# A change to a kernel

A Trainium2 kernel in Tile. Each change is traced through the code before it is run; then its result is given, and at the end why.

## The inputs

From the reference program:

~~~python
D_MODEL = 1024
BATCH = 1
SEQ = 1024
DEPTH = 2
MIX_WIDTH = D_MODEL
ATTN_WIDTH = MIX_WIDTH // 2
POOL_WIDTH = MIX_WIDTH - ATTN_WIDTH
HEAD_DIM = 64
N_HEADS = ATTN_WIDTH // HEAD_DIM
N_KV_HEADS = 2
GROUP = N_HEADS // N_KV_HEADS
KV_WIDTH = N_KV_HEADS * HEAD_DIM
WINDOW = 128
BLOCK = 128
ROT_DIM = HEAD_DIM // 4
ROPE_THETA = 500000.0
POOL_WINDOWS = (2, 4, 8, 16)
N_POOL_GROUPS = len(POOL_WINDOWS)
POOL_GROUP_WIDTH = POOL_WIDTH // N_POOL_GROUPS
IN_WIDTH = ATTN_WIDTH + 2 * KV_WIDTH + POOL_WIDTH
D_FF = ((int(np.ceil(8 * D_MODEL / 3)) + 255) // 256) * 256
N_MOD = 6
EPS = 1e-6
NEG_INF = -1e30
kernel_name = "hybrid_swa_sink_pool_swiglu_block"
_drawn_inputs = setup_inputs
def setup_inputs(seed: int = 0) -> dict:
    key = jax.random.key(seed)
    ks = jax.random.split(key, 20)
    f32 = jnp.float32
    def nrm(k, shape, scale):
        return jax.random.normal(k, shape, f32) * scale
    x = jax.random.normal(ks[0], (BATCH, SEQ, D_MODEL), f32)
    c = jax.random.normal(ks[1], (BATCH, D_MODEL), f32)
    offsets = jax.random.randint(ks[2], (BATCH, 1), 0, 4096, dtype=jnp.int32)
    positions = (offsets + jnp.arange(SEQ, dtype=jnp.int32)[None, :]).astype(jnp.int32)
    return {
        "x": x,
        "c": c,
        "positions": positions,
        "ada_w": nrm(ks[3], (DEPTH, D_MODEL, N_MOD * D_MODEL), D_MODEL ** -0.5),
        "ada_b": nrm(ks[4], (DEPTH, N_MOD * D_MODEL), 0.02),
        "w_in": nrm(ks[5], (DEPTH, D_MODEL, IN_WIDTH), D_MODEL ** -0.5),
        "b_in": nrm(ks[6], (DEPTH, IN_WIDTH), 0.02),
        "sinks": nrm(ks[7], (DEPTH, N_HEADS), 1.0),
        "pool_w": nrm(ks[8], (DEPTH, N_POOL_GROUPS, POOL_GROUP_WIDTH, POOL_GROUP_WIDTH), POOL_GROUP_WIDTH ** -0.5),
        "pool_scale": 1.0 + nrm(ks[9], (DEPTH, POOL_WIDTH), 0.1),
        "w_out": nrm(ks[10], (DEPTH, MIX_WIDTH, D_MODEL), MIX_WIDTH ** -0.5),
        "w_gate": nrm(ks[11], (DEPTH, D_MODEL, D_FF), D_MODEL ** -0.5),
        "w_up": nrm(ks[12], (DEPTH, D_MODEL, D_FF), D_MODEL ** -0.5),
        "w_down": nrm(ks[13], (DEPTH, D_FF, D_MODEL), D_FF ** -0.5),
        "g_pre_mix": 1.0 + nrm(ks[14], (DEPTH, D_MODEL), 0.02),
        "g_post_mix": 1.0 + nrm(ks[15], (DEPTH, D_MODEL), 0.02),
        "g_pre_ffn": 1.0 + nrm(ks[16], (DEPTH, D_MODEL), 0.02),
        "g_post_ffn": 1.0 + nrm(ks[17], (DEPTH, D_MODEL), 0.02),
    }
def setup_inputs(seed=0):
    import zlib
    import numpy as np
    out = dict(_drawn_inputs(seed))
    spreads = {}
    factors = {'b_in': 4.744,
     'sinks': 8.0,
     'g_pre_mix': 4.015,
     'g_post_mix': 3.755,
     'g_pre_ffn': 3.639,
     'g_post_ffn': 4.664}
    for name, (base, spread) in spreads.items():
        noise = np.random.default_rng([zlib.crc32(name.encode()), seed]).standard_normal(out[name].shape)
        drawn = base * np.exp(spread * noise) if base else spread * noise
        out[name] = __import__('jax').numpy.asarray(drawn.astype(out[name].dtype))
    for name, factor in factors.items():
        out[name] = (out[name] * factor).astype(out[name].dtype)
    return out
~~~

## The kernel

This version passes the check below. Parts that the changes do not touch are left out, as marked.

~~~python
import math
from contextlib import ExitStack
import numpy as np
import concourse.bass as bass
import concourse.tile as tile
from concourse import mybir
from concourse.masks import make_identity
from concourse._compat import with_exitstack
F32 = mybir.dt.float32
F32R = mybir.dt.float32r
BF16 = mybir.dt.bfloat16
I32 = mybir.dt.int32
AF = mybir.ActivationFunctionType
ALU = mybir.AluOpType
PSUM = bass.MemoryType.PSUM
DRAM = bass.MemoryType.DRAM
P = 128
S = 1024
D = 1024
DEPTH = 2
NH = 8
NKV = 2
GRP = NH // NKV
HD = 64
ATT = NH * HD
KVW = NKV * HD
QK = ATT + KVW
QKV = ATT + 2 * KVW
POOLW = D - ATT
INW = QKV + POOLW
DFF = 2816
NFF = DFF // P
NPAIR = NFF // 2
KD = D // P
T = 512
NT = T // P
NHALF = S // T
WINDOWS = (2, 4, 8, 16)
HALO = 16
EPS = 1e-6
THETA = 500000.0
ROT = HD // 4
RH = ROT // 2
NEG = -1e30
SCALE = HD ** -0.5
RSQRT_MAGIC = 1597463007.0
ROUND_MAGIC = 12582912.0
def two_pi_parts():
    parts, rest = [], 2.0 * math.pi
    for _ in range(6):
        step = 2.0 ** (math.floor(math.log2(rest)) - 5)
        part = math.floor(rest / step) * step
        parts.append(part)
        rest -= part
    parts.append(float(np.float32(rest)))
    return parts
# ... lines 57 to 79 left out
):
    nc = tc.nc
    const = ctx.enter_context(tc.tile_pool(name="const", bufs=1))
    sb = ctx.enter_context(tc.tile_pool(name="sb", bufs=1))
    ps = ctx.enter_context(tc.tile_pool(name="ps", bufs=1, space=PSUM))
    dr = ctx.enter_context(tc.tile_pool(name="dr", bufs=1, space=DRAM))
    SHARED = dict(
        hT=8, fn=4, raw=2, hi=3, lo=3, sa=2, sb=2, ar=2, ada=1, ph=3,
        junk=1, st=12, rs=8, ss=4, halo=8, G=1, rows=1, cols=2, colp=4, sk=2,
    )
    REGIONS = dict(
        mix=dict(cfa=2, cfb=2, qkv=6, bqkv=1, uT=4, pt=2, vz=5, rt=1, qT=1, pth=2, pwh=1, pwl=1),
        up=dict(t2=8, t1=8, t3=8, b22=8, t4=8),
        down=dict(one_b21=1, two_b21=5, one_b12=1, two_b12=5, one_b22=1, two_b22=5, bh=5, bl=2),
    )
    now = {}
    def region(name):
        if "pool" in now:
            now.pop("pool").release()
        if name:
            now.update(name=name, pool=tc.alloc_tile_pool(name=name, bufs=1, reuse_waits="tile"))
    def t_(tag, shape, dt=F32):
        if tag in SHARED:
            return sb.tile(shape, dt, tag=tag, name=tag, bufs=SHARED[tag])
        return now["pool"].tile(shape, dt, tag=tag, name=tag, bufs=REGIONS[now["name"]][tag])
    WIDE = dict(raw=2048, hi=1024, lo=1024)
    def part(tag, n=512):
        tile_, used = now.get(tag, (None, WIDE[tag]))
        if used + n > WIDE[tag]:
            tile_, used = t_(tag, [P, WIDE[tag]], F32 if tag == "raw" else F32R), 0
        now[tag] = (tile_, used + n)
        return tile_[:, used : used + n]
    region("mix")
    def acc_bank():
        return ps.tile([P, 512], F32, tag="acc", name="acc", bufs=4)
    def msc_bank():
        return ps.tile([P, 512], F32, tag="msc", name="msc", bufs=3)
    eye = t_("G", [P, D])[:, :P]
    make_identity(nc, eye)
    ident_r = const.tile([P, P], F32R, name="ident")
# ... lines 120 to 123 left out
    ones_r = const.tile([P, 1], F32R, name="ones_r")
# ... lines 125 to 129 left out
    picks = const.tile([P, 7], F32R, name="picks")
    nc.vector.tensor_copy(picks, pick_row)
    mask = const.tile([P, 2, 2 * P], F32, name="mask")
# ... lines 133 to 144 left out
    tpos = const.tile([P, HALO], I32, name="tpos")
    nc.gpsimd.iota(tpos, pattern=[[1, HALO]], base=1, channel_multiplier=0)
    rcnt = const.tile([P, len(WINDOWS), HALO], F32, name="rcnt")
# ... lines 148 to 150 left out
    c_raw = const.tile([P, KD], F32, name="c_raw")
    nc.sync.dma_start(c_raw, c[0].rearrange("(p j) -> p j", j=KD))
    c_act = const.tile([P, KD], F32, name="c_act")
    nc.scalar.activation(c_act, c_raw, AF.Silu)
    NB = S // P
    pos_i = const.tile([P, NB], I32, name="pos_i")
    nc.gpsimd.dma_start(pos_i, positions[0].rearrange("(t p) -> p t", p=P))
    cos_t = const.tile([P, NB, RH], F32, name="cos_t")
    sin_t = const.tile([P, NB, RH], F32, name="sin_t")
    ang = t_("pt", [P, NB, RH])
    turns = t_("pt", [P, NB, RH])
    pos_f = const.tile([P, NB], F32, name="pos_f")
    inv_freq = (THETA ** (-np.arange(0, ROT, 2) / ROT)).astype(np.float32)
    def rotary_tables(prev):
        after(nc.vector.tensor_copy(pos_f, pos_i), prev)
        for i in range(RH):
            nc.vector.tensor_scalar(ang[:, :, i], pos_f, float(inv_freq[i]), None, op0=ALU.mult)
        nc.vector.tensor_scalar(turns, ang, 1.0 / (2.0 * math.pi), None, op0=ALU.mult)
        nc.vector.tensor_scalar(turns, turns, ROUND_MAGIC, None, op0=ALU.add)
        nc.vector.tensor_scalar(turns, turns, ROUND_MAGIC, None, op0=ALU.subtract)
        for part in two_pi_parts():
            nc.vector.scalar_tensor_tensor(ang, turns, -part, ang, op0=ALU.mult, op1=ALU.add)
        nc.vector.tensor_scalar(ang, ang, math.pi, -math.pi, op0=ALU.min, op1=ALU.max)
        nc.scalar.activation(sin_t, ang, AF.Sin)
        nc.vector.scalar_tensor_tensor(cos_t, ang, -1.0, ang, op0=ALU.mult, op1=ALU.max)
        nc.vector.tensor_scalar(cos_t, cos_t, -1.0, math.pi / 2.0, op0=ALU.mult, op1=ALU.add)
        nc.scalar.activation(cos_t, cos_t, AF.Sin)
    def split(hi, lo, src):
        nc.scalar.activation(hi, src, AF.Copy)
        nc.vector.tensor_sub(lo, src, hi.bitcast(F32))
    def weight(*srcs):
        raw = part("raw")
        for psl, view, src in srcs:
            dst = raw[psl]
            if view:
                dst = dst.rearrange("p (a b) -> p a b", a=view)
            nc.sync.dma_start(dst, src)
        hi, lo = part("hi"), part("lo")
        split(hi, lo, raw)
        return hi, lo
    def after(ins, prev):
        tc.add_manual_dep(
            ins.ins, prev.ins.name,
            mybir.DependencyInfo(mybir.DependencyClass.NoSync, mybir.DependencyReason.DATA),
            reason="order on the same engine",
        )
    ALLP = slice(0, P)
    tiles = [slice(t * P, (t + 1) * P) for t in range(NT)]
    def mm3(dst, lh, ll, rh, rl, first, last, prev=None):
        ins = nc.tensor.matmul(dst, lh, rh, start=first, stop=False)
        if prev is not None:
            after(ins, prev)
        nc.tensor.matmul(dst, lh, rl, start=False, stop=False)
        return nc.tensor.matmul(dst, ll, rh, start=False, stop=last)
    def rsqrt_mean(ss, n):
        a = t_("rs", [P, 8])[:, :n]
        y = t_("rs", [P, 8])[:, :n]
        z = t_("rs", [P, 8])[:, :n]
        nc.vector.tensor_scalar(a, ss, 1.0 / D, EPS, op0=ALU.mult, op1=ALU.add)
        nc.vector.tensor_scalar(
            y.bitcast(I32), a.bitcast(I32), -0.5, RSQRT_MAGIC, op0=ALU.mult, op1=ALU.add
        )
        for _ in range(3):
            nc.vector.scalar_tensor_tensor(z, y, -0.5, a, op0=ALU.mult, op1=ALU.mult)
            nc.vector.tensor_mul(z, z, y)
            nc.vector.scalar_tensor_tensor(y, z, 1.5, y, op0=ALU.add, op1=ALU.mult)
        return y
    def ada_sum(l, n0, got):
        src = ada_w[l].rearrange("(p j) n -> p j n", j=KD)
        acc, ws = None, []
        for j in range(0, KD + 2, 2):
            for i, w in enumerate(ws, j - 2):
                if i == 0:
                    acc = t_("ada", [P, 512])
                    nc.vector.tensor_scalar(acc, w, c_act[:, 0:1], None, op0=ALU.mult)
                else:
                    nc.vector.scalar_tensor_tensor(
                        acc, w, c_act[:, i : i + 1], acc, op0=ALU.mult, op1=ALU.add
                    )
            ws = []
            if j < KD:
                for i in (j, j + 1):
                    w = t_("ar", [P, 512])
                    nc.sync.dma_start(w, src[:, i, n0 : n0 + 512])
                    ws.append(w)
                yield
        got += [t_("ph", [P, 512], F32R), t_("ph", [P, 512], F32R)]
        split(*got, acc)
        yield
    NROW = 6 * KD + 2 * KD + 4 + 4
    def load_cols(l):
        rows = t_("rows", [P, P])[:NROW]
        r = 0
        for src, n in (
            (ada_b[l], 6 * KD), (g_pre_mix[l], KD), (g_pre_ffn[l], KD),
            (pool_scale[l], 4), (b_in[l, QKV:INW], 4),
        ):
            (nc.sync if l else nc.scalar).dma_start(rows[r : r + n, :], src.rearrange("(r p) -> r p", p=P))
            r += n
        bank = msc_bank()
        nc.tensor.transpose(bank[:, :NROW], rows, ident[:NROW, :NROW])
        cols = t_("cols", [P, NROW])
        nc.vector.tensor_copy(cols, bank[:, :NROW])
        return cols
    CW = 2 * P
    def ada_first_load(n0):
        src = ada_w[0].rearrange("(p j) n -> p j n", j=KD)
        tags = {0: ("cfa",) * 2, 1: ("cfb",) * 2, 2: ("sa", "sa", "sb", "sb"), 3: ("cfa",) * 2}[n0 // CW]
        nj = KD // len(tags)
        ws = []
        for i, tag in enumerate(tags):
            w = t_(tag, [P, nj, 2, CW])
            for m, part in enumerate((1, 0)):
                c0 = part * D + n0
                nc.sync.dma_start(w[:, :, m, :], src[:, i * nj : (i + 1) * nj, c0 : c0 + CW])
            ws += [w[:, j].rearrange("p m n -> p (m n)") for j in range(nj)]
        return ws
    def ada_first_sum(ws):
        acc = t_("ar", [P, 512])
        last = nc.vector.tensor_scalar(acc, ws[0], c_act[:, 0:1], None, op0=ALU.mult)
        for j in range(1, KD):
            last = nc.vector.scalar_tensor_tensor(acc, ws[j], c_act[:, j : j + 1], acc, op0=ALU.mult, op1=ALU.add)
        return acc, last
    def ada_first_row(ws):
        bank = msc_bank()
        for j in range(KD):
            nc.tensor.matmul(bank[0:1, :], c_act[:, j : j + 1], ws[j], start=j == 0, stop=j == KD - 1)
        row = t_("ar", [P, 512])[0:1]
        nc.scalar.activation(row, bank[0:1, :], AF.Copy)
        return row
    def ada_first_ab(n0, acc, cols, ab):
        bank = msc_bank()
        for i in range(4):
            nc.tensor.matmul(
                bank[:, i : i + 1], acc[:, i * P : (i + 1) * P], ones[: acc.shape[0], 0:1], start=True, stop=True
            )
        o = slice(n0 // P, n0 // P + 2)
        for m, part in enumerate((1, 0)):
            k0 = part * KD + n0 // P
            nc.vector.tensor_add(ab[:, m, o], bank[:, 2 * m : 2 * m + 2], cols[:, k0 : k0 + 2])
        ada_scale(ab, 0, o, cols)
    def ada_scale(ab, sub, o, cols):
        g0 = 6 * KD + sub * KD
        nc.vector.scalar_tensor_tensor(
            ab[:, 0, o], ab[:, 0, o], 1.0, cols[:, g0 + o.start : g0 + o.stop], op0=ALU.add, op1=ALU.mult
        )
    def ada_pair(l, sub, cols, ab):
        held = {}
        def close(r, hi, lo):
            if r == 0:
                held["bank"] = msc_bank()
            dst, pick = held["bank"][0:4, :], picks[:, 3 - r : 7 - r]
            nc.tensor.matmul(dst, pick, hi, start=r == 0, stop=False)
            nc.tensor.matmul(dst, pick, lo, start=False, stop=r == 3)
            if r < 3:
                return
            rows = t_("ar", [P, 512])[0:4]
            nc.scalar.activation(rows, dst, AF.Copy)
            bank = msc_bank()
            for i in range(4):
                nc.tensor.transpose(bank[:, 4 * i : 4 * i + 4], rows[:, i * P : (i + 1) * P], ident[0:4, 0:4])
            tv = bank[:, 0:16].rearrange("p (i m o) -> p m o i", i=4, m=2)
            for m in range(2):
                k0 = (3 * sub + 1 - m) * KD
                nc.vector.tensor_add(
                    ab[:, m, :].rearrange("p (o i) -> p o i", o=2), tv[:, m],
                    cols[:, k0 : k0 + KD].rearrange("p (o i) -> p o i", o=2),
                )
            ada_scale(ab, sub, slice(0, KD), cols)
        return [
            (l, (3 * sub + 1 - r // 2) * D + r % 2 * 512, lambda hi, lo, r=r: close(r, hi, lo))
# ... lines 322 to 324 left out
    def ada_gate(l, sub):
        gates[l, sub] = row = dr.tile([1, D], F32, tag="gate", name="gate", bufs=2 * DEPTH)
        def close(half, hi, lo):
            n0 = (3 * sub + 2) * D + half * 512
            o = slice(half * 512, half * 512 + 512)
            gb = t_("ar", [P, 512])[0:1]
            gg = t_("ar", [P, 512])[0:1]
            nc.sync.dma_start(gb, ada_b[l : l + 1, n0 : n0 + 512])
            nc.sync.dma_start(gg, (g_post_ffn if sub else g_post_mix)[l : l + 1, o])
            bank = msc_bank()
            nc.tensor.matmul(bank[0:1, :], picks[:, 3:4], hi, start=True, stop=False)
# ... lines 336 to 340 left out
            (l, (3 * sub + 2) * D + half * 512, lambda hi, lo, half=half: close(half, hi, lo))
            for half in range(2)
        ]
    def load_gate(l, sub):
        G = t_("G", [P, D])
        nc.sync.dma_start(G, gates[l, sub].to_broadcast([P, D]))
        return G
    ADA = KD // 2 + 1
    def ada_stream(jobs):
        for l, n0, close in jobs:
            got = []
            yield from ada_sum(l, n0, got)
            close(*got)
    spill, normed = {}, {}
    for h in range(NHALF):
        spill[h] = x[0, h * T : (h + 1) * T, :]
    def square_sum(ss, t, i, src):
        junk = t_("junk", [P, 512], BF16)
        nc.scalar.activation(
            junk, src, AF.Square, accum_out=ss[:, 2 * t + i : 2 * t + i + 1]
        )
    def inv_rms(ss):
        n = ss.shape[1] // 2
        sm = t_("rs", [P, 8])
        nc.vector.tensor_reduce(
            sm[:, :n], ss.rearrange("p (t i) -> p t i", i=2), axis=mybir.AxisListType.X, op=ALU.add
        )
        return rsqrt_mean(sm[:, :n], n)
    def stats(xs):
        ss = t_("rs", [P, 8])
        for t in range(NT):
            for i in range(2):
                square_sum(ss, t, i, xs[t][:, i * 512 : (i + 1) * 512])
        return inv_rms(ss)
    def normalise(h, xs, rstd, keep=False):
        dst = None if keep else dr.tile([T, D], F32, tag=f"n{h}", name=f"n{h}", bufs=2)
        for t in range(NT):
            if t % 2 == 0:
                last = nc.vector.tensor_scalar(xs[t], xs[t], rstd[:, t : t + 1], None, op0=ALU.mult)
            else:
                nc.scalar.activation(xs[t], xs[t], AF.Copy, scale=rstd[:, t : t + 1])
            if not keep:
                nc.sync.dma_start(dst[t * P : (t + 1) * P, :], xs[t])
        normed[h] = dst
        return last
    def pre_norm_raw(h, k, ab, prev=None, xs=None, hf=None):
        if xs is None:
            xk = part("raw").rearrange("p (t n) -> p t n", t=NT)
            nc.sync.dma_start(
                xk, normed[h].rearrange("(t p) n -> p t n", p=P)[:, :, k * P : (k + 1) * P]
            )
            src = [xk[:, t, :] for t in range(NT)]
        else:
            src = [xt[:, k * P : (k + 1) * P] for xt in xs]
        bank = msc_bank()
        for t in range(NT):
            ins = nc.tensor.transpose(bank[:, t * P : (t + 1) * P], src[t], ident)
            if prev is not None:
                after(ins, prev)
        hf = part("raw") if hf is None else hf
        scale, shift = ab[:, 0, k : k + 1], ab[:, 1, k : k + 1]
        nc.scalar.activation(hf, bank, AF.Identity, bias=shift, scale=scale)
        return hf
    def pre_norm_piece(h, k, ab, prev=None, xs=None, keep=None, hf=None):
        hf = pre_norm_raw(h, k, ab, prev, xs, hf)
        if keep is not None:
            nc.sync.dma_start(keep, hf)
        both = t_("hT", [P, 2 * T], F32R)
        hi, lo = both[:, 0:T], both[:, T : 2 * T]
        split(hi, lo, hf)
        return hi, lo
    def load_residual(h, tag="cfa"):
        xs = []
        for t in range(NT):
            if t % 2 == 0:
                big = t_(tag, [P, 4, T]).rearrange("p (t i) n -> p t (i n)", t=2)
            nc.sync.dma_start(big[:, t % 2, :], spill[h][t * P : (t + 1) * P, :])
            xs.append(big[:, t % 2, :])
        return xs
    def post_norm(h, fn, ss, xs):
        rstd = inv_rms(ss)
        yield
        new = dr.tile([T, D], F32, tag=f"x{h}", name=f"x{h}", bufs=2)
        sq = t_("rs", [P, 8])
        for t in range(NT):
            for i in range(2):
                cs = slice(i * 512, (i + 1) * 512)
                nc.vector.scalar_tensor_tensor(
                    fn[t][:, cs], fn[t][:, cs], rstd[:, t : t + 1], xs[t][:, cs], op0=ALU.mult, op1=ALU.add
                )
                square_sum(sq, t, i, fn[t][:, cs])
            nc.sync.dma_start(new[t * P : (t + 1) * P, :], fn[t])
            yield
        spill[h] = new
        normalise(h, fn, inv_rms(sq), True)
        yield
    def scaled_add(fn, rstd, G, xt):
        nc.vector.scalar_tensor_tensor(fn, fn, rstd, G, op0=ALU.mult, op1=ALU.mult)
        nc.vector.tensor_add(fn, fn, xt)
    def post_ffn(h, fn, ss, G, keep):
        rstd = inv_rms(ss)
        new = dr.tile([T, D], F32, tag=f"x{h}", name=f"x{h}", bufs=2)
        sq = t_("rs", [P, 8])
        for t in range(NT):
            rows = slice(t * P, (t + 1) * P)
            for i in range(2):
                cs = slice(i * 512, (i + 1) * 512)
                xt = t_("ar", [P, 512])
                nc.sync.dma_start(xt, spill[h][rows, cs])
                scaled_add(fn[t][:, cs], rstd[:, t : t + 1], G[:, cs], xt)
# ... lines 451 to 453 left out
        spill[h] = new
        normalise(h, fn, inv_rms(sq), keep)
        yield
    def finish(h, t, fn, ss, G, xt=None):
        rstd = inv_rms(ss[:, 2 * t : 2 * t + 2])
        rows = slice(t * P, (t + 1) * P)
        for i in range(2):
            cs = slice(i * 512, (i + 1) * 512)
            if xt is None:
                x_ = t_("ar", [P, 512])
                nc.sync.dma_start(x_, spill[h][rows, cs])
                scaled_add(fn[t][:, cs], rstd, G[:, cs], x_)
            else:
                nc.vector.scalar_tensor_tensor(
                    fn[t][:, cs], fn[t][:, cs], rstd, xt[:, cs], op0=ALU.mult, op1=ALU.add
                )
            nc.sync.dma_start(out[0, h * T + rows.start : h * T + rows.stop, cs], fn[t][:, cs])
    def natural_proj(fn, left, wsrc, ss, G):
        K = len(left)
        for nh in range(2):
            cs = slice(nh * 512, (nh + 1) * 512)
            banks = [acc_bank() for _ in range(NT)]
            for k in range(K):
                wh, wl = weight(*wsrc(k, nh))
                lh, ll = part("hi"), part("lo")
                split(lh, ll, left[k])
                for t in range(NT):
                    mm3(banks[t], lh[:, tiles[t]], ll[:, tiles[t]], wh, wl, k == 0, k == K - 1)
                yield
            for t in range(NT):
                square_sum(ss, t, nh, banks[t])
                nc.vector.tensor_mul(fn[t][:, cs], banks[t], G[:, cs])
    def run(stream, steps=0, *others):
        others = [[o, n, 0] for o, n in others]
        i = 0
        for _ in stream:
            i += 1
            for o in others:
                while o[2] * steps < o[1] * i:
                    o[2] += 1
                    next(o[0], None)
    def drain(stream):
        for _ in stream:
            pass
    vz_zero = const.tile([P, HD], F32, name="vz_zero")
    nc.vector.memset(vz_zero, 0.0)
    halos = {}
    attn = {}
    def kv_pass(l, hT, par, qkvs, pairs=None):
        if pairs:
            dsts = [pairs[t // 2][:, t % 2 * 256 : t % 2 * 256 + 256] for t in range(NT)]
        else:
            dsts = [acc_bank()[:, :256] for _ in range(NT)]
        def rows(k):
            return weight(
                (ALLP, 2, w_in[l, k * P : (k + 2) * P, ATT:QKV].rearrange("(a p) n -> p a n", p=P))
            )
# ... lines 511 to 514 left out
        for k in range(KD):
            if k % 2 == 0:
                (wh, wl), ahead = ahead or rows(k), None
            elif pairs and k + 1 < KD:
                ahead = rows(k + 1)
            cs = slice(k % 2 * 256, k % 2 * 256 + 256)
            hi, lo = hT[k]
            for t in range(NT):
                first, second = pairs and t % 2 == 0, pairs and t % 2 == 1
                other = mm3(
                    dsts[t], hi[:, tiles[t]], lo[:, tiles[t]], wh[:, cs], wl[:, cs],
                    k == 0 and not second, k == KD - 1 and not first,
                    other if second and k in (0, KD - 1) else None,
                )
            if k % 2 == 1:
                yield
        for t in range(NT):
            nc.vector.tensor_add(qkvs[t][:, ATT:QKV], dsts[t], par["bq"][:, ATT:QKV])
    def q_pass(l, hT, par, qkvs, first=False):
        banks = [acc_bank() for _ in range(NT)]
        def rows(k):
            return weight((ALLP, None, w_in[l, k * P : (k + 1) * P, 0:ATT]))
# ... lines 537 to 540 left out
        for k in range(KD):
            wh, wl = ahead or rows(k)
            ahead = rows(k + 1) if first and k + 1 < KD else None
            hi, lo = hT[k]
            for t in range(NT):
                mm3(banks[t], hi[:, tiles[t]], lo[:, tiles[t]], wh, wl, k == 0, k == KD - 1)
            yield
        for t in range(NT):
            nc.vector.tensor_add(qkvs[t][:, 0:ATT], banks[t], par["bq"][:, 0:ATT])
    def u_pass(l, h, hT, cols, uts, piece_read):
        banks = [acc_bank() for _ in range(4)]
        for k in range(KD):
            wh, wl = weight((ALLP, None, w_in[l, k * P : (k + 1) * P, QKV:INW]))
            for g in range(4):
                sl = slice(g * P, (g + 1) * P)
                ins = mm3(banks[g], wh[:, sl], wl[:, sl], *hT[k], k == 0, k == KD - 1)
            piece_read(k, ins)
            yield
        for g in range(4):
            ut = t_("uT", [P, HALO + T])
            c0 = 6 * KD + 2 * KD + 4 + g
            nc.scalar.activation(ut[:, HALO:], banks[g], AF.Identity, bias=cols[:, c0 : c0 + 1])
            if h == 0:
                nc.gpsimd.memset(ut[:, 0:HALO], 0.0)
                halo = t_("halo", [P, HALO])
                nc.gpsimd.tensor_copy(halo, ut[:, T : T + HALO])
                halos[g] = halo
            else:
                nc.gpsimd.tensor_copy(ut[:, 0:HALO], halos[g])
            uts.append(ut)
    def att_rotary(blk, qkv):
        rot = qkv[:, 0:QK].rearrange("p (n d) -> p n d", d=HD)
# ... lines 573 to 600 left out
        hi, lo = stk[:, :, 0:4:3, :], stk[:, :, 1:3, :]
# ... lines 602 to 604 left out
        bank = msc_bank()
# ... lines 606 to 628 left out
        bank = msc_bank()
# ... lines 630 to 639 left out
        bank = msc_bank()
# ... lines 641 to 673 left out
    def att_probs(s):
        bank = msc_bank()
        for ck in range(2):
            for ii in range(2):
                i = 2 * ck + ii
                nc.tensor.transpose(
                    bank[:, i * P : (i + 1) * P], s[:, ii, ck * P : (ck + 1) * P], ident
                )
        ph = t_("pth", [P, 512], F32R)
        pl = t_("ph", [P, 512], F32R)
        split(ph, pl, bank)
        return ph, pl
    def att_values(blk, n, u, probs, cat, t):
        if n == 0 and u == 0:
            attn["pv"] = ps.tile([P, 512], F32, tag="pv", name="pv", bufs=1)
# ... lines 689 to 707 left out
    ATT_STEPS = NT * NKV * 4 + 3
    def attention(h, qkvs, nsink, cat):
        NG = NT * NKV
        prev, late = None, []
        def flush():
            while late:
                att_values(*late.pop(0))
# ... lines 715 to 742 left out
    POOL_STEPS = len(WINDOWS)
    def pool_mix(l, h, uts, cols, cat):
        raw = part("raw")
# ... lines 746 to 777 left out
        def wsrc(i, nh):
            k = order[i]
            cs = slice(nh * 512, (nh + 1) * 512)
            if k < GRP:
                return (
                    (slice(0, HD), None, w_out[l, k * HD : (k + 1) * HD, cs]),
                    (slice(HD, P), None, w_out[l, (GRP + k) * HD : (GRP + k + 1) * HD, cs]),
                )
            return ((ALLP, None, w_out[l, k * P : (k + 1) * P, cs]),)
# ... lines 787 to 789 left out
    HK = KD // 2
    B11, B12, B21, B22, T1, T2, T3, T4 = "b11", "b12", "b21", "b22", "t1", "t2", "t3", "t4"
    LEFTS = ("a11", "a12", "a22", "s1", "s2", "s3", "s4")
    def up_right():
        return {
            name: [
                [t_(name, [P, T], F32R) for _ in range(2)] for _ in range(HK)
            ]
            for name in (T2, T1, T3, B22, T4)
        }
# ... lines 800 to 812 left out
    def double(hi, lo, right):
        banks = [acc_bank() for _ in range(2)]
        for m, bank in enumerate(banks):
            for k in range(HK):
                sl = slice((m * HK + k) * P, (m * HK + k + 1) * P)
                mm3(bank, hi[:, sl], lo[:, sl], *right[k], k == 0, k == HK - 1)
        return banks
    def up_rows(w, l, kh, c0, c1):
        return w[l, kh * HK * P : (kh + 1) * HK * P, c0 * P : c1 * P].rearrange("(a p) n -> p a n", p=P)
    def halves_of(pair):
        return pair[:, 0:512], pair[:, 512:1024]
    def gated(dst, g, u):
        nc.scalar.activation(g, g, AF.Silu)
        nc.vector.tensor_mul(dst, g, u)
    def up_firsts(l, pairs, ops, kept, xs):
        jobs = [(p, kh) for p in pairs for kh in range(2)]
        def operand(p, kh):
            raw, hi, lo = part("raw", 1024), part("hi", 1024), part("lo", 1024)
            for half, w in zip(halves_of(raw), (w_gate, w_up)):
                nc.sync.dma_start(half.rearrange("p (a b) -> p a b", b=P), up_rows(w, l, kh, 2 * p, 2 * p + 1))
            split(hi, lo, raw)
            return hi, lo
# ... lines 835 to 855 left out
    def up_pair(l, p, ops, kept, xs):
# ... lines 857 to 861 left out
        X, C, U, E = (t_(tag, [P, D]) for tag in ("fn", "sa", "fn", "sb"))
# ... lines 863 to 866 left out
        def times(src, right):
            hi, lo = part("hi", 1024), part("lo", 1024)
            split(*(d.rearrange("p (a b) -> p a b", b=P) for d in (hi, lo)), src)
            return double(hi, lo, ops[right])
        def added(dst, banks, src):
            for m, bank in enumerate(banks):
                nc.vector.tensor_add(halves_of(dst)[m], bank, halves_of(src)[m])
        def keep(name, src):
            nc.sync.dma_start(kept[name][:, p, :], src)
        if xs is None:
            bank = times(a11, B11)
            for m in range(2):
# ... lines 879 to 882 left out
            gated(c0, c0, c1)
            keep("a11", c0)
            yield
        nc.vector.tensor_add(a21, a21, a22)
        nc.vector.tensor_sub(a11, a21, a11)
        bank = times(a11, T2)
# ... lines 889 to 892 left out
        bank = times(a11, T3)
        added(U, bank, X)
        yield
        bank = times(a21, T1)
        added(E, bank, U)
        added(X, bank, X)
        gated(e0, e0, e1)
        keep("a22", e0)
        yield
        bank = times(a12, B22)
        added(X, bank, X)
        gated(x0, x0, x1)
        nc.vector.tensor_add(e1, x0, e0)
        keep("s1", e1)
        nc.vector.tensor_sub(x1, e1, c0)
        keep("s2", x1)
        nc.vector.tensor_sub(x0, c0, x0)
        keep("s3", x0)
        yield
        bank = times(a22, T4)
        added(U, bank, U)
        gated(u0, u0, u1)
        keep("a12", u0)
        nc.vector.tensor_sub(u1, u0, x1)
        keep("s4", u1)
        yield
    DOWN_GROUPS = [(0, 1)] + [(p, p + 2) for p in range(1, NPAIR, 2)]
    def down_loads(l):
        wd = {name: [] for name in (B11, B21, B12, B22)}
        rows = w_down[l].rearrange("(q o p) n -> o p q n", o=2, p=P)
        def load(name, g):
            odd, dh = int(name[1]) - 1, int(name[2]) - 1
            p0, p1 = DOWN_GROUPS[g]
            tag = "hT" if name == B11 else ("one_" if p1 == 1 else "two_") + name
            w = t_(tag, [P, p1 - p0, 512])
            nc.sync.dma_start(w, rows[odd][:, p0:p1, dh * 512 : (dh + 1) * 512])
            wd[name].append(w)
        return wd, load
    def down(l, wd, load, kept, fn, ended, last):
        (c11, c12), (c21, c22) = [[[c[:, i * 512 : (i + 1) * 512] for c in fn[h]] for i in range(2)] for h in range(2)]
        b11, b21, b12, b22 = (wd[n] for n in (B11, B21, B12, B22))
        def combine(dst, a, b):
            def sums(g):
                nc.vector.tensor_sub(dst[g], a[g], b[g])
                return dst[g]
            return sums
        def add(dst, a, b):
            nc.vector.tensor_add(dst, a, b)
        def copy(dst, src):
            nc.scalar.activation(dst, src, AF.Copy)
        def e1(t, bank):
            copy(c21[t], bank)
        def e2(t, bank):
            add(c11[t], bank, c21[t])
        def e5(t, bank):
            copy(c22[t], bank)
        def e6(t, bank):
            add(c21[t], bank, c21[t])
            add(c22[t], c22[t], c21[t])
        def e3(t, bank):
            add(c12[t], bank, c22[t])
        def e7(t, bank):
            add(c22[t], bank, c22[t])
            add(c21[t], bank, c21[t])
        def e4(t, bank):
            add(c21[t], bank, c21[t])
        jobs = [
            ("p1", "a11", b11.__getitem__, e1), ("p2", "a12", b21.__getitem__, e2),
# ... lines 961 to 965 left out
        def left_of(a, p0, p1, c0, c1):
            n, w = p1 - p0, c1 - c0
            raw, lh, ll = (
                part(tag, 2 * w).rearrange("p (i n) -> p i n", n=w)[:, :n, :] for tag in ("raw", "hi", "lo")
            )
            nc.sync.dma_start(raw, kept[a][:, p0:p1, c0:c1])
            split(lh, ll, raw)
            return lh, ll
        def products(name, g, lh, ll, rights, banks, ts, evict):
            p0, p1 = DOWN_GROUPS[g]
            n = p1 - p0
            whole = g in (1, len(DOWN_GROUPS) - 1)
            for some in [range(n)] if whole else [(i,) for i in range(n)]:
                for t in ts:
                    sl = tiles[t - ts[0]]
                    for i in some:
                        mm3(
                            banks[t], lh[:, i, sl], ll[:, i, sl], *rights[i],
                            p0 + i == 0, p0 + i == NPAIR - 1,
                        )
                    if p1 == NPAIR and some[-1] == n - 1:
                        evict(t, banks[t])
                        ended(name, t)
        ahead = {"p1": B21, "p2": B12, "p5": B22}
        count = [0]
        for name, a, right, evict in jobs[:-1]:
            banks = [acc_bank() for _ in range(NT)]
            for g, (p0, p1) in enumerate(DOWN_GROUPS):
                n = p1 - p0
# ... lines 995 to 997 left out
                for i in range(n):
                    rights.append((t_("bh", [P, 512], F32R), t_("ph" if count[0] % 5 < 3 else "bl", [P, 512], F32R)))
                    count[0] += 1
                    split(*rights[i], src[:, i, :])
                if name in ahead:
                    load(ahead[name], g)
                if name == "p7":
                    right4(g)
                products(name, g, lh, ll, rights, banks, range(NT), evict)
                for _ in range(n):
                    yield
        name, a, _, evict = jobs[-1]
        kept4 = []
        for ts in ((0, 1), (2, 3)) if last else (range(NT),):
            banks = {t: acc_bank() for t in ts}
            for g, (p0, p1) in enumerate(DOWN_GROUPS):
                n = p1 - p0
                lh, ll = left_of(a, p0, p1, ts[0] * P, (ts[-1] + 1) * P)
                if len(kept4) == g:
                    tag = "one_" if p1 == 1 else "two_"
                    pair = [t_(tag + b, [P, n, 512], F32R) for b in (B12, B22)]
                    split(*pair, b21[g])
                    kept4.append([[r[:, i, :] for r in pair] for i in range(n)])
                products(name, g, lh, ll, kept4[g], banks, ts, evict)
                for _ in range(n):
                    yield
    state = {}
    def layer_cols(l):
        return dict(cols=load_cols(l), abm=t_("colp", [P, 2, KD]), abf=t_("colp", [P, 2, KD]))
    def layer_rows(l, d):
        bq = t_("bqkv", [P, QKV])
        eng = nc.sync
        eng.dma_start(bq, b_in[l : l + 1, 0:QKV].to_broadcast([P, QKV]))
        sk = t_("sk", [P, NH])
        eng.dma_start(sk, sinks[l : l + 1, :].to_broadcast([P, NH]))
        nc.vector.tensor_scalar(sk, sk, -1.0, None, op0=ALU.mult)
        d["bq"], d["nsink"] = bq, sk
    par = layer_cols(0)
    xs = []
    for t in range(NT):
        xt = t_("fn", [P, D])
        nc.sync.dma_start(xt, spill[0][t * P : (t + 1) * P, :])
        xs.append(xt)
    wss = [ada_first_load(0)]
    hts = {0: []}
    qkvs0 = [t_("qkv", [P, QKV]) for _ in range(NT)]
    queries0 = q_pass(0, hts[0], par, qkvs0, True)
    pv = ps.tile([P, 512], F32, tag="pv", name="pv", bufs=1)
    keys0 = kv_pass(0, hts[0], par, qkvs0, (pv, msc_bank()))
    acc = ada_first_row(wss[0])
    normalise(0, xs, stats(xs), True)
    next(queries0)
    next(keys0)
    wss.append(ada_first_load(CW))
    NB0 = D // CW
    def first_pieces(b):
        ada_first_ab(b * CW, acc, par["cols"], par["abm"])
        for k in (2 * b, 2 * b + 1):
            hf = t_("uT", [P, HALO + T])[:, :T]
            hts[0].append(pre_norm_piece(0, k, par["abm"], None, xs, None, hf))
    first_pieces(0)
    for b in range(NB0):
        if b + 1 < NB0:
            acc, last = ada_first_sum(wss[b + 1])
        next(queries0)
        if b + 2 < NB0:
            wss.append(ada_first_load((b + 2) * CW))
        elif b + 2 == NB0:
            layer_rows(0, par)
        else:
            xs1 = load_residual(1, "cfb")
        next(queries0)
        if b + 1 < NB0:
            first_pieces(b + 1)
        next(keys0)
    normalise(1, xs1, stats(xs1))
    rotary_tables(last)
    def ada_jobs(l):
        return ada_stream(ada_gate(l, 0) + ada_pair(l, 1, par["cols"], par["abf"]))
    FIRST = (3, 6)
    for l in range(DEPTH):
        cols = par["cols"]
        if l:
            region("mix")
            layer_rows(l, par)
        pieces = {}
        def piece_read(k, ins):
            pieces[k] = pre_norm_piece(1, k, par["abm"], ins)
        qkvs = {h: [] for h in range(NHALF)}
        uts = {h: [] for h in range(NHALF)}
        cats = {}
        qkvs[0] = [t_("qkv", [P, QKV]) for _ in range(NT)] if l else qkvs0
        def dense0():
            yield from q_pass(l, hts[0], par, qkvs[0]) if l else queries0
            yield from kv_pass(l, hts[0], par, qkvs[0]) if l else keys0
        side = ada_jobs(l)
        run(dense0(), 12 if l else 4, (side, 2 if l else 1))
        cats[0] = (t_("cfa", [P, 4, T]), t_("cfa", [P, 4, T]))
        qkvs[1] = [t_("qkv", [P, QKV]) for _ in range(NT)]
        att = attention(0, qkvs[0], par["nsink"], cats[0][0])
        def dense():
            yield from u_pass(l, 0, hts[0], cols, uts[0], piece_read)
            yield from kv_pass(l, pieces, par, qkvs[1])
            yield from q_pass(l, pieces, par, qkvs[1])
        def pool0():
            for _ in range(KD):
                yield
            yield from pool_mix(l, 0, uts[0], cols, cats[0][1])
        run(dense(), 2 * KD + 4, (att, ATT_STEPS + 2), (pool0(), 2 * KD + 4), (side, 16))
        drain(att)
        cats[1] = (t_("cfb", [P, 4, T]), t_("cfb", [P, 4, T]))
        G = load_gate(l, 0)
        fn, ss, out0 = mix_out(l, cats[0], G)
        att = attention(1, qkvs[1], par["nsink"], cats[1][0])
        run(out0, 2 * KD, (side, 4 * ADA), (att, 16))
        drain(side)
        drain(post_norm(0, fn, ss, load_residual(0)))
        run(u_pass(l, 1, pieces, cols, uts[1], lambda k, ins: None), KD, (att, 10))
        pool = pool_mix(l, 1, uts[1], cols, cats[1][1])
        kept0 = dr.tile([KD, P, T], F32, tag="h0", name="h0", bufs=DEPTH)
        hts0 = [pre_norm_piece(0, k, par["abf"], None, fn, kept0[k]) for k in range(KD)]
        ops = {B11: hts0[:HK], B21: hts0[HK:]}
        kept = {
            n: dr.tile([P, NPAIR, 512], F32, tag=f"keep{n}", name=f"keep{n}", bufs=DEPTH) for n in LEFTS
        }
        firsts_x = dr.tile([sum(FIRST), P, 1024], F32, tag="firsts", name="firsts", bufs=DEPTH)
# ... lines 1124 to 1129 left out
        drain(pool)
        xs = load_residual(1)
        fn, ss, out1 = mix_out(l, cats[1], G)
        for i, _ in enumerate(out1, 1):
            if i == 2 * KD:
                next(firsts[1])
        def second_norm():
            yield from post_norm(1, fn, ss, xs)
            region("up")
            ops.update(up_right())
            for k in range(HK):
                f0, f1 = (
                    pre_norm_raw(1, kk, par["abf"], None, fn, part_)
                    for kk, part_ in zip((k, k + HK), halves_of(t_("sa", [P, 2 * T])))
                )
                up_sums(k, f0, f1, kept0, ops)
                yield
# ... lines 1147 to 1150 left out
        if l + 1 < DEPTH:
            nxt = layer_cols(l + 1)
            jobs = ada_pair(l + 1, 0, nxt["cols"], nxt["abm"])
        side = ada_stream(ada_gate(l, 1))
        wd, load = down_loads(l)
        def ups():
            for p in range(NPAIR):
                for i, _ in enumerate(up_pair(l, p, ops, kept, firsts_x if p < sum(FIRST) else None)):
                    if p == NPAIR - 1 and i == 1:
                        for g in range(len(DOWN_GROUPS)):
                            load(B11, g)
                    yield
        run(ups(), 5 * NPAIR + 2 * (NPAIR - sum(FIRST)), (side, 2 * ADA + 4))
        drain(side)
        G = load_gate(l, 1)
        side = ada_stream(jobs)
        region("down")
        fn = [[t_(tag, [P, D]) for _ in range(NT)] for tag in ("fn",)]
        fn.append([t_(tag, [P, D]) for tag in ("sa", "sa", "sb", "sb")])
        ss = [t_("ss", [P, 8]) for _ in range(NHALF)]
        tail = []
        def ended(name, t):
            if name == "p2":
                square_sum(ss[0], t, 0, fn[0][t][:, 0:512])
            elif name == "p3":
                square_sum(ss[0], t, 1, fn[0][t][:, 512:D])
            elif name == "p7":
                square_sum(ss[1], t, 1, fn[1][t][:, 512:D])
                if not nxt:
                    nc.vector.tensor_mul(fn[1][t][:, 512:D], fn[1][t][:, 512:D], G[:, 512:D])
            elif name == "p4":
                square_sum(ss[1], t, 0, fn[1][t][:, 0:512])
                if not nxt:
                    nc.vector.tensor_mul(fn[1][t][:, 0:512], fn[1][t][:, 0:512], G[:, 0:512])
                    finish(1, t, fn[1], ss[1], G, tail[t])
        hts = {0: []}
        def between():
            for _ in range(5 * NPAIR):
                yield
            if not nxt:
                for t in range(NT):
                    xt = t_("hT", [P, D])
                    nc.sync.dma_start(xt, spill[1][t * P : (t + 1) * P, :])
                    tail.append(xt)
                    finish(0, t, fn[0], ss[0], G)
                    yield
                return
            yield from post_ffn(0, fn[0], ss[0], G, True)
            for k in range(KD):
                hts[0].append(pre_norm_piece(0, k, nxt["abm"], None, fn[0], None, t_("ada", [P, T])))
                yield
        run(
# ... lines 1203 to 1205 left out
        if nxt:
            drain(post_ffn(1, fn[1], ss[1], G, False))
            par = nxt
    region(None)
_INS = [
# ... lines 1211 to 1213 left out
_OUTS = [((1, S, D), "float32")]
def build(arrays):
    import concourse.bacc as _bacc
    nc = _bacc.Bacc("TRN2", target_bir_lowering=False, num_devices=1)
    args = []
    for name in _INS:
        a = arrays[f"in_{name}_dram"]
        args.append(
            nc.dram_tensor(f"in_{name}_dram", a.shape, mybir.dt.from_np(a.dtype), kind="ExternalInput").ap()
        )
    for i, (shape, dtype) in enumerate(_OUTS):
        dt = mybir.dt.from_np(np.dtype(dtype))
        args.append(nc.dram_tensor(f"out_{i}_dram", shape, dt, kind="ExternalOutput").ap())
    with tile.TileContext(nc) as tc:
        hybrid_decoder_kernel(tc, *args)
    return nc
def kernel(**inputs):
    from concourse.bass_utils import run_bass_kernel_spmd as _run
    arrays = {f"in_{name}_dram": np.ascontiguousarray(inputs[name]) for name in _INS}
    nc = build(arrays)
    r = _run(nc, [arrays], core_ids=[0])
    return r.results[0]["out_0_dram"]
~~~

## The check

Each version is built for the chip and then run in the instruction-level simulator with its race detector on. The run must end, and the outputs must be finite and agree with the reference within bounds. A version can fail by a data race, a semaphore race, a deadlock, NaN or inf, wrong values, a read of memory that it has not written, or a refusal by the build. The simulator fills memory that was never written with NaN and refuses most reads of bytes that still belong to an earlier tile. Tile gives a tile its slot at its first write; tiles of one tag take their slots in the order in which the code first writes them, while other ready work may be reordered; a deadlock over slots is found when the kernel is built. The race detector takes semaphore waits and drains, with what follows from them, as order. Queue order serves between TensorE's matmuls and transposes, except in the row-tile case below; on another engine it does not order a compute instruction's write after an earlier compute instruction's read, whatever the distance. It also counts as data races, when nothing orders them, two engines on one PSUM bank and 32-partition quadrant, reads included; two matmuls from different row tiles of one tiling mode into one bank and quadrant; and two Pool instructions in which different Q7 cores both read or both write the same 16 partitions, the cores being counted from each operand's start partition. A wait on an engine's compute instruction covers its earlier compute instructions. Most reads of SBUF or PSUM bytes last written under another tensor's name are refused, padding included.

## Change 1, to the kernel above

~~~diff
--- before.py
+++ after.py
@@ -265,12 +265,14 @@
                 nc.sync.dma_start(w[:, :, m, :], src[:, i * nj : (i + 1) * nj, c0 : c0 + CW])
             ws += [w[:, j].rearrange("p m n -> p (m n)") for j in range(nj)]
         return ws
-    def ada_first_sum(ws):
-        acc = t_("ar", [P, 512])
-        last = nc.vector.tensor_scalar(acc, ws[0], c_act[:, 0:1], None, op0=ALU.mult)
-        for j in range(1, KD):
-            last = nc.vector.scalar_tensor_tensor(acc, ws[j], c_act[:, j : j + 1], acc, op0=ALU.mult, op1=ALU.add)
-        return acc, last
+    def ada_first_sum(acc, ws, js):
+        for j in js:
+            c_ = c_act[:, j : j + 1]
+            if j == 0:
+                last = nc.vector.tensor_scalar(acc, ws[j], c_, None, op0=ALU.mult)
+            else:
+                last = nc.vector.scalar_tensor_tensor(acc, ws[j], c_, acc, op0=ALU.mult, op1=ALU.add)
+        return last
     def ada_first_row(ws):
         bank = msc_bank()
         for j in range(KD):
@@ -383,7 +385,14 @@
                 nc.sync.dma_start(dst[t * P : (t + 1) * P, :], xs[t])
         normed[h] = dst
         return last
-    def pre_norm_raw(h, k, ab, prev=None, xs=None, hf=None):
+    def pre_norm_raw(h, k, ab, prev=None, xs=None, hf=None, bank=None):
+        if bank is None:
+            bank = transposed(h, k, prev, xs)
+        hf = part("raw") if hf is None else hf
+        scale, shift = ab[:, 0, k : k + 1], ab[:, 1, k : k + 1]
+        nc.scalar.activation(hf, bank, AF.Identity, bias=shift, scale=scale)
+        return hf
+    def transposed(h, k, prev=None, xs=None):
         if xs is None:
             xk = part("raw").rearrange("p (t n) -> p t n", t=NT)
             nc.sync.dma_start(
@@ -397,12 +406,9 @@
             ins = nc.tensor.transpose(bank[:, t * P : (t + 1) * P], src[t], ident)
             if prev is not None:
                 after(ins, prev)
-        hf = part("raw") if hf is None else hf
-        scale, shift = ab[:, 0, k : k + 1], ab[:, 1, k : k + 1]
-        nc.scalar.activation(hf, bank, AF.Identity, bias=shift, scale=scale)
-        return hf
-    def pre_norm_piece(h, k, ab, prev=None, xs=None, keep=None, hf=None):
-        hf = pre_norm_raw(h, k, ab, prev, xs, hf)
+        return bank
+    def pre_norm_piece(h, k, ab, prev=None, xs=None, keep=None, hf=None, bank=None):
+        hf = pre_norm_raw(h, k, ab, prev, xs, hf, bank)
         if keep is not None:
             nc.sync.dma_start(keep, hf)
         both = t_("hT", [P, 2 * T], F32R)
@@ -1051,22 +1057,28 @@
     wss.append(ada_first_load(CW))
     NB0 = D // CW
     def first_pieces(b):
+        ks = (2 * b, 2 * b + 1)
+        bank = transposed(0, ks[0], None, xs)
         ada_first_ab(b * CW, acc, par["cols"], par["abm"])
-        for k in (2 * b, 2 * b + 1):
+        for k, bank in zip(ks, (bank, None)):
             hf = t_("uT", [P, HALO + T])[:, :T]
-            hts[0].append(pre_norm_piece(0, k, par["abm"], None, xs, None, hf))
+            hts[0].append(pre_norm_piece(0, k, par["abm"], None, xs, None, hf, bank))
     first_pieces(0)
     for b in range(NB0):
         if b + 1 < NB0:
-            acc, last = ada_first_sum(wss[b + 1])
-        next(queries0)
-        if b + 2 < NB0:
-            wss.append(ada_first_load((b + 2) * CW))
-        elif b + 2 == NB0:
-            layer_rows(0, par)
-        else:
-            xs1 = load_residual(1, "cfb")
-        next(queries0)
+            acc = t_("ar", [P, 512])
+        for i in range(2):
+            next(queries0)
+            if b + 1 < NB0:
+                last = ada_first_sum(acc, wss[b + 1], range(4 * i, 4 * i + 4))
+            if i:
+                continue
+            if b + 2 < NB0:
+                wss.append(ada_first_load((b + 2) * CW))
+            elif b + 2 == NB0:
+                layer_rows(0, par)
+            else:
+                xs1 = load_residual(1, "cfb")
         if b + 1 < NB0:
             first_pieces(b + 1)
         next(keys0)
~~~

### Trace

1. Hunks in order.
   - Hunk 1: `ada_first_sum(acc, ws, js)` no longer allocates the `ar` tile. It accumulates only the j in `js` and returns the last Vector instruction.
   - Hunks 2 and 3: the transposes of `pre_norm_raw` move into `transposed`, which returns a `msc` bank. `pre_norm_raw` and `pre_norm_piece` gain a trailing `bank=None`.
   - Hunk 4, `first_pieces`: the bank of the even k is transposed before `ada_first_ab`.
   - Hunk 4, loop: `acc` is allocated in the loop, and the sum is cut into j 0..3 and j 4..7. Each half comes after one `next(queries0)`, with loads, `layer_rows` or `load_residual` between the halves.
   - Tags touched include `msc` (3 banks), `ar` (2), `cfa`, `cfb`, `sa`, `sb`, `uT`. No shape changes.

2. Names and arguments. In `for k, bank in zip(ks, (bank, None))` the tuple is built before the loop rebinds `bank`, so the first trip gets the transposed bank and the second gets None. None leads to `bank = transposed(h, k, prev, xs)`, which makes its own bank. The positional call `(0, k, ab, None, xs, None, hf, bank)` matches h, k, ab, prev, xs, keep, hf, bank. The printed older call `pre_norm_raw(1, kk, par["abf"], None, fn, part_)` still puts `part_` into `hf`. `transposed` is defined below its caller but before any call runs. In its `xs is None` branch the order is still raw part for `xk`, then bank, then (in the caller) raw part for `hf`, as before.

3. Does the split sum cover every term once, starting with an overwrite? i=0 gives `range(0, 4)` and i=1 gives `range(4, 8)`, so j = 0..7 with KD = 8. At j == 0, `tensor_scalar` writes `acc` without reading it; the rest read and write `acc`. All eight are Vector instructions on one tile, so Tile tracks the read-after-write links. The Trainium skill warns that the drain between Vector instructions does not make such a read safe without a semaphore, but Tile generates those waits from the accesses. The products are summed in the same order, so values do not change.

4. Are the indices of `wss` valid? Before the loop wss holds 0 and 1. Trip b=0 sums wss[1] and appends wss[2]; b=1 sums wss[2] and appends wss[3]; b=2 sums wss[3] and calls `layer_rows`; b=3 sums nothing and runs `load_residual(1, "cfb")`. The `continue` at i=1 skips only the loads. `xs1` is therefore set at b=3, and `last` ends as the j=7 instruction of b=2, which is on Vector as `rotary_tables(last)` needs.

5. A load now sits between two halves of a sum: can it overwrite the second half's operands?
   - b=0: second half reads wss[1] in `cfb`; the load takes `sa, sa, sb, sb`, first use.
   - b=1: second half reads wss[2] in `sa`/`sb`; the load takes `cfa`, whose former tiles are wss[0], read only by `ada_first_row`.
   - b=2: wss[3] is in `cfa`; `layer_rows` writes `bqkv` and `sk`.
   - b=3: `cfb` is reloaded; wss[1] had its last reader at b=0, i=1.

   No trip recycles the tag being summed, and each reuse waits on the old tile's accessors.

6. `ar` has two slots. The first-write order is row of `ada_first_row`, then acc for b=0, 1, 2. Allocating `acc` early costs nothing, since the slot comes with the j=0 write. Each acc is released after the four matmuls of its `ada_first_ab`. No other printed `ar` user falls inside the loop. `first_pieces(b + 1)` reads the enclosing `acc`, which by then holds all eight terms; `first_pieces(0)` sees the [1, 512] row and uses `ones[: acc.shape[0], 0:1]` to match.

7. PSUM: two banks are now live together inside `first_pieces`. Call T the early transpose bank, A the bank of `ada_first_ab`, T2 the bank of the odd k, K the bank passed to `keys0`.
   - K gets its slot at its first write. The prefetch before the loop lies partly in left-out lines of `kv_pass`; its matmuls read `hT[k]`, and `hts[0]` is empty then, so the write falls in the loop, at b=0's `next(keys0)`.
   - `first_pieces(0)`: T, A, then T2 on a third bank or a freed one.
   - `first_pieces(1)`: T, A, T2 again, with A and T of trip 0 released by `tensor_add` and `activation`. K then takes a released bank.
   - `first_pieces(2)` and (3): K is held for the rest of the pass, so T and A fill the other two banks. T2 must wait.

8. Can that wait be circular? T2 needs A or T back. A needs its four matmuls and the two `tensor_add` into `ab`; neither needs T2. T needs `activation(hf, bank, ...)`, which needs `ab` from A and a `uT` slot; neither needs T2. The order written is T, A, T2, so no later bank is taken first. Three banks at the peak (K, T, A) equals `bufs=3`, and every edge points back. K itself is not required to be freed by anything in `first_pieces`. It would also hold if K's slot were reserved from the start.

9. Does holding T stall TensorE in a loop? T's transposes of trip b+1 need `xs`, normalised before, and a bank released by trip b's evacuation. A's matmuls behind them wait on `acc`, which waits on the wss DMAs and Vector. Vector's half sums now follow the weight splits inside `next(queries0)`. Those splits need raw DMAs and free `hi`/`lo` parts, which are released by projection matmuls on `hts[0]` pieces of earlier trips, issued before T of trip b+1. The chain descends. The prefetch body in `q_pass` is partly left out, but its pull count is unchanged: one before the loop and two in each of four trips.

10. Bank safety. T and A are distinct live tiles and hence distinct banks, and the Trainium skill's PSUM page puts conflicts at bank and quadrant level. T is written by TensorE and read only by ScalarE after the transposes. A is written by four one-column matmuls from the same row position, each a single start/stop, so clearing `has_written` loses no partial sum. A recycled bank waits on its previous reader, so different row tiles of successive tiles do not overlap.

11. Are scale and shift ready at the early bank? The activation still comes after `ada_first_ab` and `ada_scale`, and reads `ab[:, :, k]` for k = 2b, 2b+1, exactly the slice `o`. Only the transposes moved, and they do not read `ab`. The full 512 columns of T are written by four 128-column transposes before the read, so nothing unwritten is met.

12. Weighing. No suspicion reached a failure. The riskiest new access is the T bank held across `ada_first_ab` with K live. It closes because `hf`'s activation depends only on A, and A is returned by `nc.vector.tensor_add(ab[:, m, o], ...)`. The peak is three of three banks. The forecast is a pass, with the left-out generator lines the only remaining doubt.

Verdict before the run: it passes the check (chance of passing: 94 in 100).

### Result

The version passed the check.

## Why change 1 passed

A near version deadlocked:

~~~text
DeadlockException: Deadlock detected!
Tile vz_1329 (needed by I-1331, InstTensorCopy from kernel.py::595) is waiting for a slot of tag 'vz' (without tag= or offset=, a tile's tag is its name) of pool 'mix' (bufs=5); all of that tag's slots are held by vz_742, vz_743, vz_750, vz_965, vz_966.
Tile msc_416 (needed by I-417, InstMatmult from kernel.py::286) is waiting for a slot of tag 'msc' (without tag= or offset=, a tile's tag is its name) of pool 'ps' (bufs=3); all of that tag's slots are held by msc_152, msc_406, msc_411.
[cut]
~~~

From that version to this one:

~~~diff
--- before.py
+++ after.py
@@ -1059,7 +1059,7 @@
     def first_pieces(b):
         ks = (2 * b, 2 * b + 1)
-        banks = [transposed(0, k, None, xs) for k in ks]
+        bank = transposed(0, ks[0], None, xs)
         ada_first_ab(b * CW, acc, par["cols"], par["abm"])
-        for k, bank in zip(ks, banks):
+        for k, bank in zip(ks, (bank, None)):
             hf = t_("uT", [P, HALO + T])[:, :T]
             hts[0].append(pre_norm_piece(0, k, par["abm"], None, xs, None, hf, bank))
~~~

The order could most easily have broken in `first_pieces`, which now takes an `msc` bank before `ada_first_ab` takes its own, out of `bufs=3`. Once `keys0` has written, the `msc_bank()` handed to it stays held until `kv_pass` adds its sums. That leaves two banks.

The line `bank = transposed(0, ks[0], None, xs)` takes one of them and `ada_first_ab` the other. The `tensor_add` into `ab` frees the latter, after which the activation on `hf` can free the former. The odd k transposes only afterwards, because `zip(ks, (bank, None))` hands it None.

The near version ran `[transposed(0, k, None, xs) for k in ks]` first and so took both remaining banks. Its message shows `msc_416`, needed by matmul I-417, waiting while `msc_152`, `msc_406` and `msc_411` are held. Likely `msc_152` is the `keys0` bank, the other two are the transposes, and I-417 is in `ada_first_ab`. The transposes are freed by activations that read `ab`, which needs `msc_416`: a circle. The `vz` wait is likely a consequence.

The slot rule is Tile's: first writes of a tag follow code order. The count comes from the code and the held names from the message. The build found the deadlock, so nothing reached a chip.

The trace in hindsight. The forecast was right. Steps 7 and 8 decided it. They count the `keys0` bank, the early transpose bank and the `ada_first_ab` bank as three of `bufs=3`, and show that the odd transpose waits on a bank freed without it. Recounted, with `keys0` first writing after `first_pieces(1)`, the full case arises at `first_pieces(2)` and `first_pieces(3)`, as step 7 says.



Steps 7 and 9 lean on partly unprinted lines of `kv_pass` and `q_pass` for the prefetch. The pass settles their doubt about a stall in the build and simulator. It also settles the moved loads of step 5 under the race detector; a run on the chip is not run.

To carry over. When PSUM work is hoisted ahead of a step that needs a bank of the same tag, count the long-held banks plus those taken before that step in code order. At least one slot must be left for the bank whose result frees the hoisted ones.
